# A change to a kernel

A Trainium2 kernel in raw Bass for eight cores. Each change is traced through the code before it is run; then its result is given, and at the end why.

## The inputs

From the reference program:

~~~python
D_MODEL = 1024
BATCH = 2
SEQ = 8192
DEPTH = 1
GRID_W = 64
CTX_LEN = 256
HEAD_DIM = 64
N_Q_HEADS = 8
N_KV_HEADS = 2
GQA_GROUP = N_Q_HEADS // N_KV_HEADS
WINDOW = 128
BLOCK = 128
ROPE_BASE = 10000.0
ROPE_PAIRS = HEAD_DIM // 4
N_GMLP_GROUPS = 8
GMLP_GROUP_DIM = 64
GMLP_WIDTH = N_GMLP_GROUPS * GMLP_GROUP_DIM
CHUNK = 128
FFN_HIDDEN = ((8 * D_MODEL // 3 + 255) // 256) * 256
Q_W = N_Q_HEADS * HEAD_DIM
KV_W = N_KV_HEADS * HEAD_DIM
IN_SPLITS = (Q_W, Q_W + KV_W, Q_W + 2 * KV_W, Q_W + 2 * KV_W + GMLP_WIDTH,
             Q_W + 2 * KV_W + 2 * GMLP_WIDTH, Q_W + 2 * KV_W + 2 * GMLP_WIDTH + D_MODEL)
IN_W = Q_W + 2 * KV_W + 2 * GMLP_WIDTH + 2 * D_MODEL
LN_EPS = 1e-5
NEG_INF = -1e30
DEEPNORM_ALPHA = (2 * DEPTH) ** 0.25
DEEPNORM_BETA = (8 * DEPTH) ** -0.25
kernel_name = 'hybrid_window_gqa_gmlp_dit_block'
def setup_inputs(seed: int = 0) -> dict:
    key = jax.random.key(seed)
    ks = jax.random.split(key, 21)
    f32 = jnp.float32
    def nrm(k, shape, s):
        return jax.random.normal(k, shape, f32) * s
    return {
        'x': nrm(ks[0], (BATCH, SEQ, D_MODEL), 1.0),
        'c': nrm(ks[1], (BATCH, D_MODEL), 1.0),
        'ctx': nrm(ks[2], (BATCH, CTX_LEN, D_MODEL), 1.0),
        'c_ctx': nrm(ks[3], (D_MODEL,), 1.0),
        'w_ada': nrm(ks[4], (DEPTH, D_MODEL, 6 * D_MODEL), 0.5 * D_MODEL ** -0.5),
        'b_ada': nrm(ks[5], (DEPTH, 6 * D_MODEL), 0.02),
        'w_in': nrm(ks[6], (DEPTH, D_MODEL, IN_W), D_MODEL ** -0.5),
        'attn_sink': nrm(ks[7], (DEPTH, N_Q_HEADS), 0.5),
        'gmlp_ln_g': 1.0 + nrm(ks[8], (DEPTH, GMLP_WIDTH), 0.02),
        'gmlp_ln_b': nrm(ks[9], (DEPTH, GMLP_WIDTH), 0.02),
        'w_spatial': nrm(ks[10], (DEPTH, N_GMLP_GROUPS, CHUNK, CHUNK), CHUNK ** -0.5),
        'b_spatial': 1.0 + nrm(ks[11], (DEPTH, N_GMLP_GROUPS, CHUNK), 0.02),
        'w_branch_a': nrm(ks[12], (DEPTH, Q_W, D_MODEL), Q_W ** -0.5),
        'w_branch_b': nrm(ks[13], (DEPTH, GMLP_WIDTH, D_MODEL), GMLP_WIDTH ** -0.5),
        'w_out': nrm(ks[14], (DEPTH, D_MODEL, D_MODEL), DEEPNORM_BETA * D_MODEL ** -0.5),
        'ln1_g': 1.0 + nrm(ks[15], (DEPTH, D_MODEL), 0.02),
        'ln1_b': nrm(ks[16], (DEPTH, D_MODEL), 0.02),
        'w_ffn_in': nrm(ks[17], (DEPTH, D_MODEL, 2 * FFN_HIDDEN), D_MODEL ** -0.5),
        'w_ffn_out': nrm(ks[18], (DEPTH, FFN_HIDDEN, D_MODEL), DEEPNORM_BETA * FFN_HIDDEN ** -0.5),
        'ln2_g': 1.0 + nrm(ks[19], (DEPTH, D_MODEL), 0.02),
        'ln2_b': nrm(ks[20], (DEPTH, D_MODEL), 0.02),
    }
~~~

## The kernel

This version passes the check below. Parts that the changes do not touch are left out, as marked.

~~~python
import numpy as np
from contextlib import ExitStack
import concourse.bass as bass
import concourse.mybir as mybir
from concourse.bass_utils import run_bass_kernel_spmd
F32 = mybir.dt.float32
BF16 = mybir.dt.bfloat16
AF = mybir.ActivationFunctionType
ALU = mybir.AluOpType
NCORES = 8
D = 1024
T = 2048
NT = 16
TH = 2304
# ... lines 15 to 22 left out
SEQ = 8192
# ... lines 24 to 30 left out
    def at(self, off, dtype, *shape):
        esz = 4 if dtype == F32 else 2
        n = int(np.prod(shape))
        assert off % esz == 0 and off + n * esz <= self.nbytes, ("arena overflow", off, shape)
        a = self.t[:, off // 2: (off + n * esz) // 2]
        if dtype == F32:
            a = a.bitcast(F32)
        if len(shape) == 2:
            a = a.rearrange('p (a b) -> p a b', a=shape[0])
        elif len(shape) == 3:
            a = a.rearrange('p (a b c) -> p a b c', a=shape[0], b=shape[1])
        return a
    def new(self, dtype, *shape):
        off = self.top
        self.top += (int(np.prod(shape)) * (4 if dtype == F32 else 2) + 63) // 64 * 64
        return self.at(off, dtype, *shape)
# ... lines 47 to 54 left out
def flat(ap):
    return ap.rearrange('p a b -> p (a b)')
FIRST = [('u', 0), ('q', 0), ('u', 1), ('q', 1), ('u', 2), ('q', 2), ('u', 3), ('q', 3), ('q', 4)]
GROUPS = [[('x', 1 + 4 * g + i) for i in range(4)] for g in range(4)]
GROUPS.append([('x', 0), ('x', NT + 1), ('c', 0), ('c', 1)])
COLKIND = {0: 0, 1: 0, 2: 1, 3: 1, 6: 2, 7: 2, 8: 3, 9: 3}
# ... lines 61 to 68 left out
class Front:
    def __init__(self):
        self.steps = []
# ... lines 72 to 74 left out
        self.hT = [[None] * 8 for _ in GROUPS]
        self.turned = {}
# ... lines 77 to 80 left out
        self.even = {'act': 0, 'dve': 0}
        self.rope_last = [None, None]
        self.late = [4, 5, 6, 7, 8, 9]
        self.n_issued = self.n_done = 0
        self.ring = [None, None]
        self.gvec, self.modc = [], []
    def add(self, *step):
        self.steps.append(step)
# ... lines 89 to 98 stand in the diff
    def rope(self):
        n, m, g, b0, f0, b1 = self.open_qk.pop(0)
        f1 = self.fill(b1)
        self.add('rope', n, m, g, b0, f0, b1, f1)
        self.perm.append((b1, f1))
        self.rope_last[g % 2] = (b1, f1)
        self.roped += 1
        if m < 4:
            self.q[g] = self.roped
        else:
            self.k[g] = self.roped
# ... lines 110 to 117 stand in the diff
    def vals(self, g, b, tiles=(0, 1, 2, 3)):
        f = self.fill(b) if tiles[0] == 0 else self.fills[b]
        self.add('v', g, b, f, tiles)
        for kind, ti in GROUPS[g]:
            (self.v if kind == 'x' else self.vc)[ti] = (b, f)
    def vb(self, g, i):
        b = self.u_bank()
        f = self.fill(b)
# ... lines 126 to 131 left out
    def stats(self, g, i):
        self.add('lnst', g, i)
    def rstd(self, g):
# ... lines 135 to 137 left out
    def turn(self, g, chunks, banks):
        fs = tuple(self.fill(b) for b in banks)
        self.turned[(g, chunks[0])] = (banks, fs)
        self.turned[g] = (banks[-1], fs[-1])
        self.add('turn', g, chunks, banks, fs)
    def out(self, g, chunks, banks):
        banks, fs = self.turned[(g, chunks[0])]
        self.add('out', g, chunks, banks, fs)
        for n, c in enumerate(chunks):
            if n % 2:
                self.hT[g][c] = ('free%d' % banks[n // 2], fs[n // 2])
            else:
                eng = 'act' if (c // 2) % 2 == 0 else 'dve'
                self.even[eng] += 1
                self.hT[g][c] = ('h_' + eng, self.even[eng])
# ... lines 153 to 164 stand in the diff
            self.n_issued += 1
            self.add('issue', self.late[n], n, self.ring[n % 2])
    def late_mod(self, b):
        n = self.n_done
        self.n_done += 1
        blk = self.late[n]
        f = self.fill(b)
        self.ring[n % 2] = (b, f)
        if blk in COLKIND:
            self.add('modc', blk, n, b, f)
            self.modc.append((b, f))
        else:
            self.add('gvec', blk, n, b, f)
            self.gvec.append((b, f))
# ... lines 179 to 183 left out
    def simple(self, name):
        self.add(name)
    def scores0(self, s):
        self.add('sc', 0, s)
    def group_seq(self, g):
        s = []
        for m in range(4):
# ... lines 191 to 213 stand in the diff
        n = 0
        for fn, *args in seq:
            fn(*args)
            if fn == self.rope:
                continue
            if fn == self.vb:
# ... lines 220 to 245 left out
    def build(self):
        for g in (0, 1):
            for i in range(4):
                self.stats(g, i)
            self.rstd(g)
            for i in range(4):
# ... lines 252 to 268 stand in the diff
        more(s1, 2, (self.late_mod, 6), (self.issue,))
        more(s1, 8, (self.late_mod, 7), (self.issue,))
        for i in range(4):
# ... lines 272 to 286 stand in the diff
        self.rope()
        self.rope_load(4)
        s3 = self.side_of(4, 0, 7)
        more(s3, 3, (self.late_mod, 1))
        more(s3, 7, (self.late_mod, 0))
        self.units([w for m in range(4) for w in ((self.u, m, 3), (self.vb, 3, m))], s3)
        self.qk(4, 4)
# ... lines 294 to 297 left out
        self.vals(4, self.u_bank())
        self.rope()
        assert not self.open_v and not self.open_qk
        self.before_scores = list(self.fills)
        for m in range(5):
            self.scores0(m)
# ... lines 304 to 310 stand in the diff
    steps = []
    for j in range(NT + 1):
        nxt, cur = j + 1 < NT, j < NT
        if nxt:
            steps.append(('sc', j + 1, 0))
        if cur:
            steps += [('gm', j), ('gmout', j)]
# ... lines 318 to 337 left out
class Back:
    def __init__(self, fills):
        self.steps = []
# ... lines 341 to 343 left out
        self.pairs = (0, 2, 6)
# ... lines 345 to 348 left out
    def add(self, *step):
        self.steps.append(step)
    def fill(self, b):
        self.fills[b] += 1
        return self.fills[b]
    def at(self, slot, *step):
        self.slots.setdefault(slot, []).append(step)
    def run(self, slot):
        for step in self.slots.pop(slot, []):
# ... lines 358 to 364 left out
    def gu(self, r, tg, fi):
        b0 = self.pairs[self.n_gu % len(self.pairs)]
# ... lines 367 to 374 left out
    def build(self):
        n1 = 32
        for t in range(NT):
            early = t < 12
# ... lines 379 to 407 left out
        for n, (r, tg) in enumerate(order):
            for fi in range(FG):
                u = n1 + 2 * n + fi
                self.run((u, 'x'))
                unit = self.gu(r, tg, fi)
# ... lines 413 to 429 left out
            if (r, tg) == (5, 0):
                b0 = self.pairs[self.n_gu % len(self.pairs)]
# ... lines 432 to 436 left out
    def down(self):
        tiles = []
        for t in range(NT):
            n = 2 if t < NT - 1 else 4
            banks = [(t % 4 * 2 + i) % 8 for i in range(n)]
            tiles.append([(b, self.fill(b), slice(i * D // n, (i + 1) * D // n)) for i, b in enumerate(banks)])
        return tiles
def build_nc():
    nc = bass.Bass("TRN2", target_bir_lowering=False)
    es = ExitStack()
    def din(name, shape):
        return nc.dram_tensor(name, list(shape), F32, kind="ExternalInput").ap()
# ... lines 449 to 455 stand in the diff
    wu_d = din("wu", [4, 128, 8 * 128])
    wvvb_d = din("wvvb", [128, 8 * 640])
    wc1_d = din("wc1", [8, 128, 24 * 128])
    wout_d = din("wout", [128, 8 * 1024])
    wst_d = din("wst", [128, 8 * 128])
    bsbc_d = din("bsbc", [128, 512])
    wff1_d = din("wff1", [NR, 128, 8 * 512])
# ... lines 463 to 477 left out
    A = Arena(nc, es, ARENA_BYTES)
    bank = es.enter_context(nc.psum_tensor("bank", [128, 8 * 512], F32))
    def bk(i):
        return bank[:, i * 512:(i + 1) * 512]
# ... lines 482 to 489 left out
    modc = A.new(F32, 64)
    sc = A.new(BF16, 16)
# ... lines 492 to 501 left out
    hT = A.new(BF16, 8, TH)
    h2T = hT
    RB = A.top
    RC = RB + 64 * 1024
    RD = RC + 36 * 1024
    RE = RD + 32 * 1024
# ... lines 508 to 520 left out
    dens = A.at(RF + 4096, F32, 2, 16)
    assert RF + 5120 <= RC
    wqk = A.at(RC, BF16, 5, 8, 128)
    wu = A.at(RC + 10240, BF16, 4, 8, 128)
    wvvb = A.at(RC + 18432, BF16, 8, 640)
# ... lines 526 to 532 stand in the diff
    rt1 = [A.at(RD + 28 * 1024 + i * 2048, F32, 512) for i in range(2)]
    cvec_f = A.at(RE, F32, 16)
    badac = A.at(RE + 64, F32, 64)
    g1bc = A.at(RE + 384, F32, 1024)
    RG = RE + 384 + 4096
    wring1 = [A.at(RG + i * 8192, BF16, 8, 512) for i in range(2)]
# ... lines 539 to 560 left out
    wg2 = [A.at(RD + i * 8192, BF16, 8, 512) for i in range(2)]
# ... lines 562 to 568 left out
    def mcol(kind, chunk, which):
        return modc4[:, kind, chunk, which:which + 1]
    def modcols(blk):
        lo = (COLKIND[blk] * 8 + (blk % 2) * 4) * 2
        return lo, lo + 8
    front = Front().build()
# ... lines 575 to 581 left out
    def S(name):
        if name not in handles:
            handles[name] = es.enter_context(nc.semaphore(name))
        return handles[name]
    def tile_of(g, i):
        kind, ti = GROUPS[g][i]
# ... lines 588 to 605 left out
    def _(pe):
        new = Fresh()
        def empty(b, f):
            if f > 1 and new('free%d' % b, f - 1):
                pe.wait_ge(S('free%d' % b), f - 1)
        def rows(g, k):
            name, v = front.hT[g][k]
            if new(name, v):
                pe.wait_ge(S(name), v)
        def late_mod_block(blk, w, pm):
            lo, _ = modcols(blk)
            for s in range(4):
                for k in range(8):
                    ins = pe.matmul(pm[:, lo + 2 * s:lo + 2 * s + 2], lhsT=w[:, k, s * 128:(s + 1) * 128],
                                    rhs=sc[:, k:16:8], start=(k == 0), stop=(k == 7))
            return ins
        def scores(n, j, s):
            i2 = n % 2
            ksrc, _, _, (kname, kv_) = keys(j, s)
            if n < 2:
                for b in (2 * i2, 2 * i2 + 1):
                    if new('free%d' % b, front.before_scores[b]):
                        pe.wait_ge(S('free%d' % b), front.before_scores[b])
            if new(kname, kv_):
                pe.wait_ge(S(kname), kv_)
            if new('roped', front.q[j // 4]):
                pe.wait_ge(S('roped'), front.q[j // 4])
# ... lines 633 to 639 left out
        for step in front.steps:
            kind, a = step[0], step[1:]
            if kind == 'turn':
                g, chunks, banks, fs = a
                if new('ld_ident', 16):
                    pe.wait_ge(S('ld_ident'), 16)
                for b, f in zip(banks, fs):
                    empty(b, f)
                for i in range(4):
                    if new('xn', 4 * g + i + 1):
                        pe.wait_ge(S('xn'), 4 * g + i + 1)
                    for n, c in enumerate(chunks):
                        b = banks[n // 2]
                        ins = pe.transpose(bkb(b)[:, (n % 2) * 512 + i * 128:(n % 2) * 512 + (i + 1) * 128],
# ... lines 654 to 665 stand in the diff
                empty(b, f)
                late_mod_block(blk, wring1[n % 2], bk(b)).then_inc(S('full%d' % b))
            elif kind == 'gvec':
                blk, n, b, f = a
                pe.wait_ge(S('ld_ring%d' % (n % 2)), 16 * (n // 2 + 1))
# ... lines 671 to 685 left out
            elif kind == 'qk':
                n, m, g, b, f = a
                cols = 512 if g < 4 else 256
                if new('ld_wqk%d' % m, 16):
                    pe.wait_ge(S('ld_wqk%d' % m), 16)
# ... lines 691 to 696 left out
            elif kind == 'rope':
                n, m, g, b0, f0, b1, f1 = a
                cols = 512 if g < 4 else 256
# ... lines 700 to 751 left out
        for step in attn:
# ... lines 753 to 800 left out
        for step in back.steps:
# ... lines 802 to 832 left out
            elif kind == 'gup':
                r, tg, fi, b0, f0, f1 = a
# ... lines 835 to 841 left out
                for i, f in ((0, f0), (1, f1)):
                    empty(b0 + i, f)
                    for k in range(8):
                        lo = i * 256 + fi * 128
# ... lines 846 to 848 left out
            elif kind == 'g2':
# ... lines 850 to 853 left out
                for half, f in enumerate(fs):
# ... lines 855 to 857 left out
                    ins.then_inc(S('full%d' % (b0 + half)))
# ... lines 859 to 871 left out
    def _(act):
        new = Fresh()
        def exp_of(n, j, s):
# ... lines 875 to 877 left out
            act.activation(out=flat(PT[(j % 2) * 5 + s]), in_=bk2(2 * i2), func=AF.Exp,
                           scale=0.125)._wait_ge(S('scores'), n + 1).then_inc(S('exp'))
        act.activation(out=sc, in_=cvec_f, func=AF.Silu)._wait_ge(S('ld_cvec'), 16).then_inc(S('silu'))
        n_sc = 0
        for step in front.steps:
            kind, a = step[0], step[1:]
            if kind == 'lnn':
                g, i, turned = a
                if turned and new('full%d' % turned[0], turned[1]):
                    act.wait_ge(S('full%d' % turned[0]), turned[1])
                r = row_at(g, i)
                act.activation(out=xnh[i], in_=rows_in(g, i)[0], func=AF.Identity, scale=mvr[:, r, 2:3],
                               bias=mvr[:, r, 3:4])._wait_ge(S('lnb'), g + 1).then_inc(S('xn'))
            elif kind == 'rawout':
                g, banks, fs = a
                for n in (0, 2):
                    b = banks[n]
# ... lines 895 to 908 stand in the diff
                    if (c // 2) % 2:
# ... lines 910 to 917 stand in the diff
                        parts = [(hT[:, c, 2048:2304], src[:, 0:256], 0), (hcT[:, c, :], src[:, 256:512], 1)]
                    for dst, sr, which in parts:
                        ins = act.activation(out=dst, in_=sr, func=AF.Identity, scale=mcol(1, c, which),
                                             bias=mcol(0, c, which))._wait_ge(S('full%d' % b), fs[n // 2])
                    ins.then_inc(S('free%d' % b) if n % 2 else S('h_act'))
            elif kind == 'qk':
                n, m, g, b, f = a
                cols = 512 if g < 4 else 256
# ... lines 926 to 953 left out
            elif kind == 'kc':
                b, f = a
                act.activation(out=kcT, in_=bk(b)[:, 0:CTX], func=AF.Copy)._wait_ge(S('full%d' % b), f).then_inc(S('free%d' % b))
# ... lines 957 to 960 left out
        for step in attn:
# ... lines 962 to 964 left out
        for step in back.steps:
# ... lines 966 to 978 left out
            elif kind == 'norm1':
                t, = a
                act.activation(out=wk[t % NWK], in_=wk[t % NWK], func=AF.Identity, scale=mvr[:, t % 4, 2:3],
                               bias=mvr[:, t % 4, 3:4])._wait_ge(S('nb1'), t + 1).then_inc(S('n1'))
            elif kind == 'norm2':
# ... lines 984 to 986 left out
                act.activation(out=xnb[t % 4], in_=wk[t % NWK], func=AF.Identity, scale=mvr[:, 4 + t % 4, 2:3],
                               bias=mvr[:, 4 + t % 4, 3:4])._wait_ge(S('nb2'), t + 1).then_inc(S('n2'))
            elif kind == 'hout':
# ... lines 990 to 996 left out
                for c in (1, 3, 5, 7):
                    h = h2T[:, c, g * 512:(g + 1) * 512]
                    act.activation(out=h, in_=h, func=AF.Identity, scale=mcol(3, c, 0),
                                   bias=mcol(2, c, 0)).then_inc(S('h2_act'))
            elif kind == 'guo':
                q, r, tg, fi, b0, f0, f1 = a
# ... lines 1003 to 1007 left out
        for t in range(NT):
            act.activation(out=mvr[:, t % 4, 4:5], in_=mvr[:, t % 4, 1:2], func=AF.Sqrt, bias=epst[:, 0:1],
                           scale=1.0)._wait_ge(S('ag3'), t + 1).then_inc(S('sd'))
    @block.vector
    def _(dve):
        new = Fresh()
        done = {'dve_step': 0, 'res': 0}
        def link(ins, name='dve_step'):
            done[name] += 1
            ins.then_inc(S(name))
            return done[name]
        def mod_out(blk, b, f):
            lo, hi = modcols(blk)
            if new('ld_badac', 16):
                dve.wait_ge(S('ld_badac'), 16)
            ins = dve.tensor_tensor(out=modc[:, lo:hi], in0=bk(b)[:, lo:hi], in1=badac[:, lo:hi],
                                    op=ALU.add)._wait_ge(S('full%d' % b), f)
            if COLKIND[blk] in (1, 3):
                v = link(ins)
                ins = dve.tensor_scalar(out=modc[:, lo:hi], in0=modc[:, lo:hi], scalar1=1.0, scalar2=None,
                                        op0=ALU.add)._wait_ge(S('dve_step'), v)
            ins.then_inc(S('free%d' % b))
        def band_mask(n, j, s):
# ... lines 1031 to 1033 left out
            dve.tensor_tensor(out=pt, in0=pt, in1=masks[:, mi:mi + 1, :].to_broadcast([128, 8, 128]),
                              op=ALU.mult)._wait_ge(S('exp'), n + 1).then_inc(S('right' if s else 'left'))
        def row_stats(st, mv, w, name, v, sem):
            dve.bn_stats(out=st[:, 0:6], in_=w[:, 0:512])._wait_ge(S(name), v)
            v = link(dve.bn_stats(out=st[:, 6:12], in_=w[:, 512:1024]))
            dve.bn_aggr(out=mv[:, 0:2], in_=st[:, 0:12])._wait_ge(S('dve_step'), v).then_inc(S(sem))
        for step in front.steps:
# ... lines 1041 to 1045 left out
            elif kind == 'lnrs':
                g, = a
                rs = slice(row_at(g, 0), row_at(g, 0) + 4)
                dve.scalar_tensor_tensor(out=mvr[:, rs, 3:4], in0=mvr[:, rs, 0:1], scalar=-1.0, in1=mvr[:, rs, 2:3],
                                         op0=ALU.mult, op1=ALU.mult)._wait_ge(S('lrs'), g + 1).then_inc(S('lnb'))
            elif kind == 'rawout':
                g, banks, fs = a
                for n in (1, 3):
                    b = banks[n]
# ... lines 1055 to 1068 stand in the diff
                    if (c // 2) % 2 == 0:
# ... lines 1070 to 1077 stand in the diff
                        parts = [(hT[:, c, 2048:2304], src[:, 0:256], 0), (hcT[:, c, :], src[:, 256:512], 1)]
                    for dst, sr, which in parts:
# ... lines 1080 to 1087 stand in the diff
            elif kind == 'gvec':
                blk, n, b, f = a
                which, half = BCFORM[blk]
                if new('ld_g1b', 16):
                    dve.wait_ge(S('ld_g1b'), 16)
                dst = g1bc[:, half * 512:(half + 1) * 512]
                dve.tensor_tensor(out=dst, in0=bk(b), in1=dst, op=ALU.add)._wait_ge(S('full%d' % b), f).then_inc(S('free%d' % b))
            elif kind == 'bsum':
# ... lines 1096 to 1098 left out
                dve.tensor_tensor(out=bsbc, in0=bk(7), in1=bsbc, op=ALU.add)._wait_ge(S('full7'), f).then_inc(S('free7'))
            elif kind == 'rope':
                n, m, g, b0, f0, b1, f1 = a
                cols, r, rp = 512 if g < 4 else 256, n % 2, ropet[g % 2]
# ... lines 1103 to 1106 left out
                dve.tensor_tensor(out=rt1[r][:, 0:cols], in0=bk(b0)[:, 0:cols], in1=rp[:, 0, 0:cols],
                                  op=ALU.mult)._wait_ge(S('raw'), n + 1).then_inc(S('free%d' % b0))
                dve.tensor_tensor(out=rt2[r][:, 0:cols], in0=bk(b1)[:, 0:cols], in1=rp[:, 1, 0:cols],
                                  op=ALU.mult)._wait_ge(S('full%d' % b1), f1).then_inc(S('free%d' % b1))
            elif kind == 'vnst':
# ... lines 1112 to 1115 left out
                v = link(dve.bn_stats(out=st[:, 0:6], in_=gvb[mt % 2])._wait_ge(S('free%d' % b), f))
                dve.bn_aggr(out=mv[:, 0:2], in_=st[:, 0:6])._wait_ge(S('dve_step'), v).then_inc(S('vag'))
            elif kind == 'vnn':
                mt, = a
                mv = mvr[:, 4 + mt % 2]
                dve.tensor_scalar(out=vn[:, mt, :], in0=gvb[mt % 2], scalar1=mv[:, 0:1], scalar2=mv[:, 2:3],
                                  op0=ALU.subtract, op1=ALU.mult)._wait_ge(S('vrs'), mt + 1).then_inc(S('vn'))
            elif kind == 'sc' and a[1] in (0, 2):
                band_mask(a[1], *a)
        for step in attn:
# ... lines 1126 to 1130 left out
            elif kind == 'gmout':
# ... lines 1132 to 1139 left out
                for c in range(4):
                    cs = slice(c * 128, (c + 1) * 128)
                    ins = dve.scalar_tensor_tensor(out=sbt[r][:, cs], in0=bk(b)[:, cs], scalar=glgc[:, c:c + 1],
# ... lines 1143 to 1163 left out
        for step in back.steps:
# ... lines 1165 to 1173 left out
            elif kind == 'evac':
# ... lines 1175 to 1178 left out
                for half, f in ((0, f4), (1, f5)):
                    hs = slice(half * 512, (half + 1) * 512)
# ... lines 1181 to 1211 left out
            elif kind == 'guo':
                q, r, tg, fi, b0, f0, f1 = a
# ... lines 1214 to 1231 left out
        def last_norm(t):
# ... lines 1233 to 1236 left out
            for hs in halves:
                link(dve.scalar_tensor_tensor(out=y[:, hs], in0=y[:, hs], scalar=mv[:, 0:1], in1=ln2g[:, hs],
                                              op0=ALU.subtract, op1=ALU.mult)._wait_ge(S('ag3'), t + 1))
            v = link(dve.reciprocal(out=mv[:, 2:3], in_=mv[:, 4:5])._wait_ge(S('sd'), t + 1))
            for hs in halves:
                dve.scalar_tensor_tensor(out=y[:, hs], in0=y[:, hs], scalar=mv[:, 2:3], in1=ln2b[:, hs], op0=ALU.mult,
                                         op1=ALU.add)._wait_ge(S('dve_step'), v).then_inc(S('yo'))
        for t, pieces in enumerate(down):
# ... lines 1245 to 1248 left out
            for i, (b, f, cs) in enumerate(pieces):
# ... lines 1250 to 1255 left out
                dve.tensor_tensor(out=y[:, cs], in0=bk(b)[:, 0:cs.stop - cs.start], in1=g2bc[:, cs],
                                  op=ALU.mult)._wait_ge(S('full%d' % b), f).then_inc(S('free%d' % b))
# ... lines 1258 to 1261 left out
                v = link(dve.bn_stats(out=st[:, i * 6:(i + 1) * 6], in_=y[:, cs])._wait_ge(S('res'), v))
            dve.bn_aggr(out=mvr[:, sl, 0:2], in_=st[:, 0:6 * len(pieces)])._wait_ge(S('dve_step'), v).then_inc(S('ag3'))
        last_norm(NT - 1)
    @block.gpsimd
    def _(pool):
        new = Fresh()
        done = {'pool_step': 0}
        def load(dst, src, sem):
            pool.dma_start(out=dst, in_=src, max_dma_last_dim=4096).then_inc(S(sem), 16)
        def rstd(n, mv, name, v, sem):
            done['pool_step'] += 1
            pool.tensor_scalar(out=mv[..., 4:5], in0=mv[..., 1:2], scalar1=EPS, scalar2=None,
                               op0=ALU.add)._wait_ge(S(name), v).then_inc(S('pool_step'))
            half = neghalf[:, 0:1] if n == 1 else neghalf[:, 0:n].unsqueeze(2)
# ... lines 1276 to 1295 stand in the diff
        pool.wait_ge(S('halves'), 2)
        for step in front.steps:
            kind, a = step[0], step[1:]
            if kind == 'lnrs':
                g, = a
                r = row_at(g, 0)
                rstd(4, mvr[:, r:r + 4], 'lag', 4 * (g + 1), 'lrs')
            elif kind == 'vnst':
                mt = a[0]
                rstd(1, mvr[:, 4 + mt % 2], 'vag', mt + 1, 'vrs')
            elif kind == 'issue':
# ... lines 1307 to 1313 stand in the diff
            elif kind == 'rope':
                n, m, g, b0, f0, b1, f1 = a
                cols, r = 512 if g < 4 else 256, n % 2
                dst = qT[:, m, g * 512:g * 512 + cols] if m < 4 else kT[:, g * 512:g * 512 + cols]
                if new('free%d' % b0, f0):
                    pool.wait_ge(S('free%d' % b0), f0)
                pool.tensor_tensor(out=dst, in0=rt1[r][:, 0:cols], in1=rt2[r][:, 0:cols],
                                   op=ALU.add)._wait_ge(S('free%d' % b1), f1).then_inc(S('roped'))
        for step in attn:
            kind, a = step[0], step[1:]
            if kind == 'gmout':
# ... lines 1325 to 1328 left out
                pool.tensor_tensor(out=ybT[:, :, t * 128:(t + 1) * 128], in0=sbt[t % 2].rearrange('p (a b) -> p a b', a=4),
                                   in1=guT[:, :, t * 128:(t + 1) * 128], op=ALU.mult)._wait_ge(S('gmo'), t + 1).then_inc(S('yb'))
            elif kind == 'wout':
                n, = a
                r, k, hs = n % 2, n // 2, slice((n % 2) * 512, (n % 2 + 1) * 512)
# ... lines 1334 to 1339 left out
                pool.tensor_tensor(out=woutb[:, k, hs], in0=wstage[r], in1=g1bc[:, hs],
                                   op=ALU.mult)._wait_ge(S('ld_wos%d' % r), 16 * (n // 2 + 1)).then_inc(S('wsc'))
# ... lines 1342 to 1353 left out
        for step in back.steps:
# ... lines 1355 to 1368 left out
            elif kind == 'norm1':
# ... lines 1370 to 1372 left out
                pool.tensor_tensor(out=wk[t % NWK], in0=wk[t % NWK], in1=ln1g, op=ALU.mult)._wait_ge(
# ... lines 1374 to 1381 left out
            elif kind == 'w2ld':
# ... lines 1383 to 1390 left out
                load(flat(w2[i]), wff2_d[i], 'ld_w2_%d' % i)
            elif kind == 'g2ld':
                if new('n2', NT):
                    pool.wait_ge(S('n2'), NT)
                for i in range(NWK):
                    v = 16 * len(range(i, NT, NWK))
# ... lines 1397 to 1403 stand in the diff
    @block.sync
    def _(sp):
        new = Fresh()
        def load(dst, src, sem):
            sp.dma_start(out=dst, in_=src).then_inc(S(sem), 16)
        def rope_load(g):
            cols = 512 if g < 4 else 256
            load(ropet[g % 2][:, 0, 0:cols], ropec_d[:, g * 512:g * 512 + cols], 'ld_rope%d' % (g % 2))
            load(ropet[g % 2][:, 1, 0:cols], ropes_d[:, g * 512:g * 512 + cols], 'ld_rope%d' % (g % 2))
        load(cvec_f, cvec, 'ld_cvec')
        load(badac, badac_d, 'ld_badac')
        for g in (0, 1):
# ... lines 1416 to 1425 stand in the diff
        for step in front.steps:
            kind, a = step[0], step[1:]
            if kind == 'lnn':
                g, i, _ = a
                if 2 <= g and g + 1 < len(GROUPS):
                    sp.wait_ge(S('xn'), 4 * g + i + 1)
                    load(xin[i], tile_of(g + 1, i), 'ld_x%d' % i)
            elif kind == 'ropeld':
                g, last = a
                sp.wait_ge(S('free%d' % last[0]), last[1])
# ... lines 1436 to 1441 left out
        for step in attn:
            if step[0] == 'wout':
                n = step[1]
                if n == 0:
                    vb_, vf = front.v[GROUPS[3][3][1]]
                    sp.wait_ge(S('roped'), qk_pend)
                    sp.wait_ge(S('free%d' % vb_), vf)
                elif n >= 2:
                    sp.wait_ge(S('wsc'), n - 1)
                load(wstage[n % 2], wout_d[:, n * 512:(n + 1) * 512], 'ld_wos%d' % (n % 2))
        sp.wait_ge(S('ya'), NT)
        sp.wait_ge(S('yb'), NT)
        sp.wait_ge(S('wsc'), wsc_all)
        load(ln1b, ln1b_d.rearrange('p (a b) -> p a b', a=2), 'ld_ln1')
        load(ln1g, ln1g_d, 'ld_ln1')
        for step in back.steps:
            kind, a = step[0], step[1:]
            if kind == 'wkx':
                t, = a
                if t >= NWK:
                    sp.wait_ge(S('n2'), t - NWK + 1)
                    if new('st_xmid%d' % (t % NWK), 16 * (t // NWK)):
                        sp.wait_ge(S('st_xmid%d' % (t % NWK)), 16 * (t // NWK))
# ... lines 1465 to 1484 left out
        def store(t):
            y = y0[t % NY]
            for h in range(2):
                hs = slice(h * 512, (h + 1) * 512)
# ... lines 1489 to 1497 left out
        for i in range(NY):
            for h in range(2):
                sp.wait_ge(S('st_out%d_%d' % (i, h)), 16 * len(range(i, NT, NY)))
    es.close()
    return nc
def _rope_tables(start):
    pos = np.concatenate([np.arange(start, start + T), np.arange(start - 128, start), np.arange(start + T, start + T + 128)])
    rows = (pos // 64).astype(np.float64)
    cols = (pos % 64).astype(np.float64)
# ... lines 1507 to 1527 left out
def prep_inputs(inp):
    f = lambda a: np.ascontiguousarray(np.asarray(a, dtype=np.float32))
    x = f(inp['x']); c = f(inp['c']); ctx = f(inp['ctx']); c_ctx = f(inp['c_ctx'])
    w_ada = f(inp['w_ada'])[0]; b_ada = f(inp['b_ada'])[0]; w_in = f(inp['w_in'])[0]
    sink = f(inp['attn_sink'])[0]
    glg = f(inp['gmlp_ln_g'])[0]; glb = f(inp['gmlp_ln_b'])[0]
    w_s = f(inp['w_spatial'])[0]; b_s = f(inp['b_spatial'])[0]
    w_a = f(inp['w_branch_a'])[0]; w_b = f(inp['w_branch_b'])[0]; w_out = f(inp['w_out'])[0]
    ln1g = f(inp['ln1_g'])[0]; ln1b = f(inp['ln1_b'])[0]; ln2g = f(inp['ln2_g'])[0]; ln2b = f(inp['ln2_b'])[0]
    w_ffn_in = f(inp['w_ffn_in'])[0]; w_ffn_out = f(inp['w_ffn_out'])[0]
# ... lines 1538 to 1544 stand in the diff
    qkcols = qcols + list(range(512, 640))
    def mtile(w):
        m = w.shape[1] // 128
        return np.ascontiguousarray(w.reshape(8, 128, m, 128).transpose(2, 1, 0, 3)).reshape(m, 128, 1024)
    wqk = mtile(w_in[:, qkcols])
    wu = mtile(w_in[:, 768:1280])
    wvvb = ktile(w_in[:, list(range(640, 768)) + list(range(1280, 1792))])
    wga = w_in[:, 1792:2816]
    wgb = w_in[:, 2816:3840]
    wc1 = np.zeros((8, 128, 24, 128), np.float32)
# ... lines 1555 to 1560 left out
    wc1 = wc1.reshape(8, 128, 24 * 128)
    wout_t = ktile(w_out)
# ... lines 1563 to 1568 left out
    badac = np.zeros((128, 4, 8, 2), np.float32)
    for kind, off in enumerate((0, 1024, 3072, 4096)):
        badac[:, kind, :, :] = b_ada[off:off + 1024].reshape(8, 128).T[:, :, None]
    badac = badac.reshape(128, 64)
    badabc = np.ascontiguousarray(np.broadcast_to(
# ... lines 1574 to 1583 left out
    wff1 = wff1.reshape(NR, 128, 4096)
    wff2 = wff2.reshape(NR, 128, FG * 1024)
    ident = np.eye(128, dtype=np.float32)
    perm = _perm_matrix()
    ki = np.arange(128)[:, None]
    qi = np.arange(128)[None, :]
    maskP = (ki >= qi).astype(np.float32)
# ... lines 1591 to 1597 stand in the diff
    for core in range(NCORES):
        b = core // 4
        seg = core % 4
        start = seg * T
        xhalo = np.zeros((TH, D), np.float32)
        lo = max(start - 128, 0)
        hi = min(start + T + 128, SEQ)
# ... lines 1605 to 1611 left out
        m.update(xh=xhalo, ctxb=np.ascontiguousarray(ctx[b]), cvec=cv, ropec=rc, ropes=rs, masks=np.ascontiguousarray(mk))
# ... lines 1613 to 1622 left out
    for core in range(NCORES):
# ... lines 1624 to 1627 left out
~~~

## The check

Each version is built for the chip and then run in the instruction-level simulator with its race detector on. The run must end, and the outputs must be finite and agree with the reference within bounds. A version can fail by a data race, a semaphore race, a deadlock, NaN or inf, wrong values, a read of memory that it has not written, or a refusal by the build. The simulator fills memory that was never written with NaN and refuses most reads of bytes that still belong to an earlier tile.

## Change 1, to the kernel above

~~~diff
--- before.py
+++ after.py
@@ -89,10 +89,10 @@
     def fill(self, b):
         self.fills[b] += 1
         return self.fills[b]
-    def qk(self, m, g, pairs=((0, 1), (2, 1))):
+    def qk(self, m, g, pair=None, pairs=((0, 1), (2, 1))):
         n = self.nqk
         self.nqk += 1
-        b0, b1 = pairs[n % 2]
+        b0, b1 = pair or pairs[n % 2]
         f0 = self.fill(b0)
         self.add('qk', n, m, g, b0, f0)
         self.open_qk.append((n, m, g, b0, f0, b1))
@@ -110,8 +110,8 @@
     def u_bank(self, banks=(4, 5)):
         self.nu += 1
         return banks[(self.nu - 1) % len(banks)]
-    def u(self, m, g):
-        b = self.u_bank()
+    def u(self, m, g, b=None):
+        b = self.u_bank() if b is None else b
         f = self.fill(b)
         self.add('u', m, g, b, f)
         self.gu[g] = (b, f)
@@ -153,12 +153,11 @@
     def raw_out(self, g, banks):
         _, fs = self.turned[(g, 0)]
         self.add('rawout', g, banks, fs)
-    def scale(self, g, c):
-        banks, fs = self.turned[(g, 0)]
-        self.add('scale', g, c, banks[c // 2], fs[c // 2])
-        eng = 'act' if (c // 2) % 2 == 0 else 'dve'
-        self.even[eng] += 1
-        self.hT[g][c] = ('h_' + eng, self.even[eng])
+    def chunk(self, c):
+        banks, fs = self.turned[(1, 0)]
+        self.add('chunk', c, banks[c // 2], fs[c // 2])
+        for g in (0, 1):
+            self.hT[g][c] = ('hs', c + 1)
     def issue(self):
         if self.n_issued < len(self.late):
             n = self.n_issued
@@ -191,23 +190,15 @@
             s += [(self.qk, m, g), (self.u, m, g), (self.rope,), (self.vb, g, m)]
         return s + [(self.qk, 4, g)]
     def pair_seq(self):
-        s = []
-        for kd, m in FIRST[:4]:
-            s += [(self.u if kd == 'u' else self.qk, m, g) for g in (0, 1)]
-            if kd == 'u' and m:
-                s.insert(-1, (self.rope,))
-                s.append((self.rope,))
-        s += [(self.vb, 0, 0), (self.rope,), (self.vb, 0, 1), (self.rope,)]
-        n = 2
-        for kd, m in FIRST[4:7]:
-            for g in (0, 1):
-                s += [(self.u if kd == 'u' else self.qk, m, g), (self.vb, n // 4, n % 4)]
-                if kd == 'q':
-                    s.append((self.rope,))
-                n += 1
-        s += [(self.v_first, 0), (self.qk, 3, 0), (self.v_first, 1), (self.rope,), (self.qk, 3, 1), (self.qk, 4, 0),
-              (self.rope,), (self.qk, 4, 1), (self.rope,)]
-        return s
+        def both(kd, m):
+            return [(self.u if kd == 'u' else self.qk, m, g) for g in (0, 1)]
+        r = [(self.rope,)]
+        vb = [(self.vb, n // 4, n % 4) for n in range(8)]
+        u0, q0, u1, q1, u2, q2, u3, q3, q4 = (both(kd, m) for kd, m in FIRST)
+        s = [u0[0] + (4,), u0[1] + (5,), q0[0] + ((0, 1),), q0[1] + ((2, 1),), u1[0] + (6,), u1[1] + (7,), q1[0] + ((3, 1),)]
+        s += [q1[1] + ((4, 1),)] + r + [u2[0] + (5,)] + r + [u2[1] + (6,)] + r + q2[:1] + r + q2[1:]
+        s += vb[:1] + r + vb[1:2] + r + u3[:1] + vb[2:3] + u3[1:] + vb[3:4] + q3[:1] + vb[4:5] + r + q3[1:] + vb[5:6] + r
+        return s + [(self.v_first, 0)] + q4[:1] + vb[6:7] + r + vb[7:] + q4[1:] + [(self.v_first, 1)] + r
     def v_first(self, g):
         self.vals(g, self.u_bank())
     def units(self, seq, side):
@@ -252,17 +243,15 @@
                 self.norm(g, i)
             self.turn(g, tuple(range(8)), (4, 5, 6, 7))
             self.raw_out(g, (4, 5, 6, 7))
-        for n, blk in enumerate((0, 2, 1, 3)):
-            self.add('mod0', blk, self.fill(blk))
-            if n % 2:
-                for g in (0, 1):
-                    for c in range(2 * n - 2, 2 * n + 2):
-                        self.scale(g, c)
+        early = len(self.steps)
+        self.add('first', [])
+        for c in range(8):
+            self.chunk(c)
         def more(side, n, *work):
             side.setdefault(n, []).extend(work)
-        lo, hi = ((0, 1, 2, 3), (6, 7)), ((4, 5, 6, 7), (2, 3))
-        s0 = {16: [(self.simple, 'spc')], 17: [(self.issue,)], 18: [(self.stats, 2, 0)],
-              20: [(self.stats, 2, 1)], 21: [(self.issue,)], 22: [(self.stats, 2, 2), (self.stats, 2, 3), (self.rstd, 2)],
+        lo, hi = ((0, 1, 2, 3), (6, 7)), ((4, 5, 6, 7), (3, 6))
+        s0 = {18: [(self.simple, 'spc'), (self.issue,)], 20: [(self.stats, 2, 0)], 21: [(self.stats, 2, 1), (self.issue,)],
+              22: [(self.stats, 2, 2), (self.stats, 2, 3), (self.rstd, 2)],
               24: [(self.norm, 2, 0)], 25: [(self.norm, 2, 1)], 26: [(self.norm, 2, 2)], 27: [(self.norm, 2, 3)]}
         s1 = self.side_of(3, 1, 12)
         more(s1, 1, (self.simple, 'cb'))
@@ -272,15 +261,16 @@
             more(s1, min(10 + i, 12), (self.stats, 4, i))
         more(s1, 12, (self.rstd, 4), (self.late_mod, 6), (self.issue,))
         self.units(self.pair_seq(), s0)
-        self.rope()
+        self.steps[early] = ('first', [s for s in self.steps[early + 9:] if s[0] in ('u', 'qk')][:7])
+        self.early = set(self.steps[early][1])
         self.rope_load(2)
         self.rope_load(3)
-        self.late_mod(6)
+        self.turn(2, *lo)
+        self.out(2, *lo)
+        self.turn(2, *hi)
+        self.out(2, *hi)
+        self.late_mod(7)
         self.issue()
-        self.turn(2, *lo)
-        self.turn(2, *hi)
-        self.out(2, *lo)
-        self.out(2, *hi)
         self.units(self.group_seq(2), s1)
         self.vals(2, self.u_bank())
         self.bs_sum()
@@ -304,7 +294,7 @@
             if m:
                 self.vals(3, 7, (m - 1,))
                 self.rope()
-            self.qk(m, 3, ((4, 5), (6, 5)))
+            self.qk(m, 3, pairs=((4, 5), (6, 5)))
         self.rope()
         return self
 def attention_steps():
@@ -449,7 +439,8 @@
     xh = din("xh", [TH, D])
     ctxb = din("ctxb", [CTX, D])
     cvec = din("cvec", [128, 16])
-    wada = din("wada", [12, 128, 8 * 512])
+    wada = din("wada", [8, 128, 8 * 512])
+    wadac = din("wadac", [8, 128, 16 * 128])
     badac_d = din("badac", [128, 64])
     badabc_d = din("badabc", [128, 2048])
     wqk_d = din("wqk", [5, 128, 8 * 128])
@@ -526,7 +517,7 @@
     hcT = A.at(RC + 28672, BF16, 8, CTX)
     scb = A.at(RC + 32768, BF16, 8, 128)
     wst = A.at(RC + 34816, BF16, 8, 128)
-    wring0 = [A.at(RB + i * 8192, BF16, 8, 512) for i in range(4)]
+    wring0 = [A.at(RB + i * 4096, BF16, 16, 128) for i in range(8)]
     xin = [A.at(RD + i * 4096, F32, D) for i in range(4)]
     xin1 = [A.at(RB + 32 * 1024 + i * 4096, F32, D) for i in range(4)]
     ropet = [A.at(RD + 20 * 1024 + i * 4096, F32, 2, 512) for i in range(2)]
@@ -654,12 +645,37 @@
                                            xnh[i][:, c * 128:(c + 1) * 128], ident)
                         if i == 3 and n % 2:
                             ins.then_inc(S('full%d' % b))
-            elif kind == 'mod0':
-                blk, f = a
-                pe.wait_ge(S('ld_wada%d' % blk), 16)
-                if new('silu', 1):
-                    pe.wait_ge(S('silu'), 1)
-                late_mod_block(blk, wring0[blk], bk(blk)).then_inc(S('full%d' % blk))
+            elif kind == 'first':
+                units, = a
+                for c in range(9):
+                    if c < 8:
+                        pe.wait_ge(S('ld_wadac%d' % c), 16)
+                        if new('silu', 1):
+                            pe.wait_ge(S('silu'), 1)
+                        for i in range(2):
+                            for k in range(8):
+                                ins = pe.matmul(bk(1)[:, i * 16 + 2 * c:i * 16 + 2 * c + 2], lhsT=wring0[c][:, 8 * i + k, :],
+                                                rhs=sc[:, k:16:8], start=(k == 0), stop=(k == 7))
+                        ins.then_inc(S('mod'))
+                    for unit in units if c else []:
+                        k = c - 1
+                        if unit[0] == 'u':
+                            m, g, b, f = unit[1:]
+                            w, name = wu, 'ld_wu%d' % m
+                        else:
+                            n, m, g, b, f = unit[1:]
+                            w, name = wqk, 'ld_wqk%d' % m
+                        if new(name, 16):
+                            pe.wait_ge(S(name), 16)
+                        if k == 0:
+                            empty(b, f)
+                        rows(g, k)
+                        ins = pe.matmul(bk(b), lhsT=w[:, m, k, :], rhs=hT[:, k, g * 512:(g + 1) * 512],
+                                        start=(k == 0), stop=(k == 7))
+                        if k == 7:
+                            ins.then_inc(S('full%d' % b))
+            elif step in front.early:
+                continue
             elif kind == 'modc':
                 blk, n, b, f = a
                 pe.wait_ge(S('ld_ring%d' % (n % 2)), 16 * (n // 2 + 1))
@@ -895,14 +911,6 @@
                     act.activation(out=hT[:, 2 * n:2 * n + 2, g * 512:(g + 1) * 512],
                                    in_=bkb(b).rearrange('p (a b) -> p a b', a=2),
                                    func=AF.Copy)._wait_ge(S('full%d' % b), fs[n]).then_inc(S('free%d' % b))
-            elif kind == 'scale':
-                g, c, b, f = a
-                if (c // 2) % 2 == 0:
-                    if new('free%d' % b, f):
-                        act.wait_ge(S('free%d' % b), f)
-                    h = hT[:, c, g * 512:(g + 1) * 512]
-                    act.activation(out=h, in_=h, func=AF.Identity, scale=mcol(1, c, 0),
-                                   bias=mcol(0, c, 0))._wait_ge(S('free%d' % (2 + c // 4)), 1).then_inc(S('h_act'))
             elif kind == 'out':
                 g, chunks, banks, fs = a
                 for n, c in enumerate(chunks):
@@ -910,8 +918,8 @@
                         continue
                     b = banks[n // 2]
                     src = bkb(b)[:, (n % 2) * 512:(n % 2 + 1) * 512]
-                    if new('free%d' % (2 + c // 4), 1):
-                        act.wait_ge(S('free%d' % (2 + c // 4)), 1)
+                    if new('hs', 8):
+                        act.wait_ge(S('hs'), 8)
                     if g < 4:
                         parts = [(hT[:, c, g * 512:(g + 1) * 512], src, 0)]
                     else:
@@ -1055,14 +1063,21 @@
                     dve.tensor_copy(out=hT[:, 2 * n:2 * n + 2, g * 512:(g + 1) * 512],
                                     in_=bkb(b).rearrange('p (a b) -> p a b', a=2))._wait_ge(
                                         S('full%d' % b), fs[n]).then_inc(S('free%d' % b))
-            elif kind == 'scale':
-                g, c, b, f = a
-                if (c // 2) % 2:
-                    if new('free%d' % b, f):
-                        dve.wait_ge(S('free%d' % b), f)
-                    h = hT[:, c, g * 512:(g + 1) * 512]
-                    dve.tensor_scalar(out=h, in0=h, scalar1=mcol(1, c, 0), scalar2=mcol(0, c, 0), op0=ALU.mult,
-                                      op1=ALU.add)._wait_ge(S('free%d' % (2 + c // 4)), 1).then_inc(S('h_dve'))
+            elif kind == 'chunk':
+                c, b, f = a
+                cols = modc.rearrange('p (a b) -> p a b', a=4)[:, 0:2, 2 * c:2 * c + 2]
+                bias = badac.rearrange('p (a b) -> p a b', a=4)[:, 0:2, 2 * c:2 * c + 2]
+                if new('ld_badac', 16):
+                    dve.wait_ge(S('ld_badac'), 16)
+                v = link(dve.tensor_tensor(out=cols, in0=bk(1)[:, 0:32].rearrange('p (a b) -> p a b', a=2)[:, :, 2 * c:2 * c + 2],
+                                           in1=bias, op=ALU.add)._wait_ge(S('mod'), c + 1))
+                v = link(dve.tensor_scalar(out=cols[:, 1], in0=cols[:, 1], scalar1=1.0, scalar2=None,
+                                           op0=ALU.add)._wait_ge(S('dve_step'), v))
+                if new('free%d' % b, f):
+                    dve.wait_ge(S('free%d' % b), f)
+                h = hT[:, c, 0:1024]
+                dve.tensor_scalar(out=h, in0=h, scalar1=mcol(1, c, 0), scalar2=mcol(0, c, 0), op0=ALU.mult,
+                                  op1=ALU.add)._wait_ge(S('dve_step'), v).then_inc(S('hs'))
             elif kind == 'out':
                 g, chunks, banks, fs = a
                 for n, c in enumerate(chunks):
@@ -1070,8 +1085,8 @@
                         continue
                     b = banks[n // 2]
                     src = bkb(b)[:, (n % 2) * 512:(n % 2 + 1) * 512]
-                    if new('free%d' % (2 + c // 4), 1):
-                        dve.wait_ge(S('free%d' % (2 + c // 4)), 1)
+                    if new('hs', 8):
+                        dve.wait_ge(S('hs'), 8)
                     if g < 4:
                         parts = [(hT[:, c, g * 512:(g + 1) * 512], src, 0)]
                     else:
@@ -1080,8 +1095,6 @@
                         ins = dve.tensor_scalar(out=dst, in0=sr, scalar1=mcol(1, c, which), scalar2=mcol(0, c, which),
                                                 op0=ALU.mult, op1=ALU.add)._wait_ge(S('full%d' % b), fs[n // 2])
                     ins.then_inc(S('free%d' % b) if n % 2 else S('h_dve'))
-            elif kind == 'mod0':
-                mod_out(a[0], a[0], a[1])
             elif kind == 'modc':
                 blk, n, b, f = a
                 mod_out(blk, b, f)
@@ -1276,20 +1289,23 @@
             pool.tensor_tensor(out=mv[..., 2:3], in0=mv[..., 4:5], in1=half,
                                op=ALU.pow)._wait_ge(S('pool_step'), done['pool_step']).then_inc(S(sem))
         load(ident, ident_d, 'ld_ident')
-        for blk in (0, 2, 1, 3):
-            load(flat(wring0[blk]), wada[blk], 'ld_wada%d' % blk)
+        for c in range(2):
+            load(flat(wring0[c]), wadac[c], 'ld_wadac%d' % c)
         pool.memset(neghalf, -0.5).then_inc(S('halves'))
         pool.memset(epst, EPS).then_inc(S('halves'))
         pool.memset(vaug[:, :, :, 64:66], 1.0).then_inc(S('ones'))
         pool.memset(vcaug[:, :, :, 64:66], 1.0).then_inc(S('ones'))
-        for kd, m in FIRST:
+        for n, (kd, m) in enumerate(FIRST):
             if kd == 'u':
                 load(flat(wu[:, m]), wu_d[m], 'ld_wu%d' % m)
             else:
                 load(flat(wqk[:, m]), wqk_d[m], 'ld_wqk%d' % m)
             if (kd, m) == ('q', 0):
                 load(perm, perm_d, 'ld_perm')
-            if (kd, m) == FIRST[3]:
+            if n == 3:
+                for c in range(2, 8):
+                    load(flat(wring0[c]), wadac[c], 'ld_wadac%d' % c)
+            if n == 5:
                 load(flat(wvvb), wvvb_d, 'ld_wvvb')
         pool.tensor_copy(out=scb, in_=sc[:, 0:8].unsqueeze(2).to_broadcast([128, 8, 128]))._wait_ge(
             S('silu'), 1).then_inc(S('scb'))
@@ -1307,7 +1323,7 @@
                 blk, n, ring = a
                 if ring and new('full%d' % ring[0], ring[1]):
                     pool.wait_ge(S('full%d' % ring[0]), ring[1])
-                load(flat(wring1[n % 2]), wada[blk], 'ld_ring%d' % (n % 2))
+                load(flat(wring1[n % 2]), wada[blk - 4], 'ld_ring%d' % (n % 2))
             elif kind == 'cb':
                 for dst, src in ((flat(wst), wst_d), (glbb, glb_d), (flat(masks), masks_d)):
                     load(dst, src, 'ld_cb')
@@ -1397,7 +1413,7 @@
                     if new('st_xmid%d' % i, v):
                         pool.wait_ge(S('st_xmid%d' % i), v)
                 for i in range(2):
-                    load(flat(wg2[i]), wada[10 + i], 'ld_g2w%d' % i)
+                    load(flat(wg2[i]), wada[6 + i], 'ld_g2w%d' % i)
                 for i in range(2):
                     pool.wait_ge(S('ld_g2w%d' % i), 16)
                 pool.tensor_copy(out=scb2, in_=sc[:, 0:8].unsqueeze(2).to_broadcast([128, 8, 128])).then_inc(S('scb2'))
@@ -1416,10 +1432,10 @@
             for i in range(4):
                 dst, sem, _ = rows_in(g, i)
                 load(dst, tile_of(g, i), sem)
-        sp.wait_ge(S('ld_wada3'), 16)
+        sp.wait_ge(S('ld_wadac6'), 16)
         rope_load(0)
         rope_load(1)
-        sp.wait_ge(S('ld_wqk%d' % FIRST[-1][1]), 16)
+        sp.wait_ge(S('ld_wqk%d' % FIRST[-2][1]), 16)
         for i in range(4):
             sp.wait_ge(S('xn'), i + 1)
             load(xin[i], tile_of(2, i), 'ld_x%d' % i)
@@ -1538,7 +1554,8 @@
     def ktile(w):
         n = w.shape[1]
         return np.ascontiguousarray(w.reshape(8, 128, n).transpose(1, 0, 2)).reshape(128, 8 * n)
-    wada_t = np.ascontiguousarray(w_ada.reshape(8, 128, 12, 512).transpose(2, 1, 0, 3)).reshape(12, 128, 4096)
+    wada_t = np.ascontiguousarray(w_ada.reshape(8, 128, 12, 512).transpose(2, 1, 0, 3)).reshape(12, 128, 4096)[4:]
+    wadac_t = np.ascontiguousarray(w_ada[:, 0:2048].reshape(8, 128, 2, 8, 128).transpose(3, 1, 2, 0, 4)).reshape(8, 128, 2048)
     qcols = []
     for cc in range(4):
         qcols += list(range(cc * 64, cc * 64 + 64)) + list(range((4 + cc) * 64, (4 + cc) * 64 + 64))
@@ -1591,7 +1608,7 @@
     maskN = (ki <= qi).astype(np.float32)
     zero = np.zeros((128, 128), np.float32)
     bc = lambda v: np.ascontiguousarray(np.broadcast_to(v[None, :], (128, v.shape[0])))
-    shared = dict(wada=wada_t, badac=badac, badabc=badabc, wqk=wqk, wu=wu, wvvb=wvvb, wc1=wc1, wout=wout_t,
+    shared = dict(wada=np.ascontiguousarray(wada_t), wadac=wadac_t, badac=badac, badabc=badabc, wqk=wqk, wu=wu, wvvb=wvvb, wc1=wc1, wout=wout_t,
                   wst=wst, bsbc=bsbc, wff1=wff1, wff2=wff2, ident=ident, perm=perm, esink=bc(sink),
                   glgc=np.ascontiguousarray(glg.reshape(4, 128).T), glb=bc(glb), ln1g=bc(ln1g), ln1b=bc(ln1b), ln2g=bc(ln2g), ln2b=bc(ln2b))
     in_maps = []
~~~

### Trace

1. The diff, in order.
- `qk` gains `pair`; `u` gains `b`.
- `scale` becomes `chunk(c)`, with semaphore `hs`.
- `pair_seq` is rewritten with explicit banks 0, 2, 3, 4, 5, 6, 7 and rotation bank 1.
- `mod0` steps become one `first` step plus eight `chunk` steps; turn 2 changes its banks and order; `late_mod(6)` becomes `late_mod(7)`.
- `wada` shrinks to 8 blocks; `wadac` is new, 8 blocks of [128, 2048].
- `wring0` becomes 8 tiles of 16x128 bf16.
- PE: `first` interleaves modulation matmuls in bank 1 with seven units.
- ACT: scaling leaves; `out` waits on `hs`.
- DVE: `chunk` reads bank 1 and scales 1024 columns of hT.
- Pool, SP and host: loads, waits and block indices change.

2. Are the weights laid out as read? `w_ada[:, 0:2048].reshape(8, 128, 2, 8, 128)` is (k, p, i, c, m). `.transpose(3, 1, 2, 0, 4)` gives (c, p, i, k, m), so `wring0[c][:, 8 * i + k, :]` is kind i, row block k, chunk c. Kind 0 is offset 0 and kind 1 offset 1024, as in `badac`. Each tile is 16*128*2 = 4096 bytes, and eight take 32 KiB, the old extent, ending where `xin1` starts. Late blocks 4..9 read `wada[blk - 4]`, indices 0..5; blocks 10 and 11 read `wada[6 + i]`. All agree with `[4:]`.

3. Who writes modc before use? For c=0, `cols` is columns 0:2 of kinds 0 and 1. The add writes both kinds, the second instruction waits on `dve_step` and adds 1 to kind 1, and the scaling waits on that second value. The increments come from DVE in order, so bias and scale are both written. ACT in `out` waits `hs` 8, after all chunks. The context columns (which = 1) are in the same two-column slices.

4. Is hT raw before it is scaled? Chunk c takes `turned[(1, 0)]`: banks 4..7, fill 2. `new('free%d' % b, f)` waits for the second rawout of that bank; the first came earlier from the same engine. PE `rows` then waits `hs` c+1. This access is ordered.

5. Which units are early? The first seven `u`/`qk` steps are u0 in banks 4, 5; q0 in 0, 2; u1 in 6, 7; q1[0] in 3. Bank 1 is not among them. Banks 4..7 have fill 3 and `empty` waits free 2. Banks 0, 2, 3 have fill 1 and no earlier user. Each bank holds one accumulation group, so interleaving over k clears no other group's written bits.

6. Do the `early` lookups work? `step in front.early` hashes steps; the step holding a list is `first`, which the preceding `elif` catches. The printed others hold ints, None and tuples.

7. Is there a cycle over banks or ropes? q1[1] is fill 4 of bank 4 and waits free4 at 3, the evacuation of u0[0], which ACT meets before q1[0] and q1[1]. Rope 0 follows. Ten qk steps meet ten rope steps: three by u2, one in q2, two after vb0 and vb1, two in q3, one after vb6, one last; the extra `self.rope()` is gone. Turn 2 takes banks 6, 7, then `out` frees them, then banks 3, 6 follow; bank 6 is freed by an `out` already listed. `late_mod(7)` needs free7 from the same `out`. The raw-buffer waits are left out. No cycle is seen.

8. Does PE reach the modulation matmuls without blocking DVE? Iteration c issues modulation c, increments `mod`, then does k = c-1 after waiting `hs` c. Chunk c-1 needs `mod` at c, reached one iteration earlier. At c=7 modulation 7 follows `hs` 6; at c=8 only units run, waiting `hs` 8. Progress is sound.

9. Is bank 1 ordered between PE and DVE? PE writes `bk(1)[:, i * 16 + 2 * c:...]` and DVE reads `bk(1)[:, 0:32]...[:, :, 2 * c:2 * c + 2]` after `mod` c+1. The bytes of different chunks are disjoint, but all lie in the same 2 KiB bank, on all 128 partitions.
First trip: PE finishes modulation 0 and increments `mod` to 1. `units if c else []` is empty, so PE goes on to c=1, whose waits are `ld_wadac1` and the already-met `silu`. Neither comes from DVE. Meanwhile chunk 0, released by `mod` 1, reads bank 1. Nothing orders that read against the sixteen matmuls of modulation 1.
Middle trip, c=4: before modulation 4, PE has waited `hs` 3 through `rows(g, 2)`, so chunk 2 is done. Chunk 3, released by `mod` 4, may read bank 1 during modulation 4. The early matmuls take time but are no ordering.
Last: modulation 7 follows `hs` 6, so only chunks 0..5 are done; chunk 6's read is unordered with it.

10. Does disjointness of columns excuse it? The Trainium skill, page "PSUM — Partial Sum Buffer", states that a TensorE write and a VectorE read in one bank and quadrant at once collide even at disjoint columns, with an error and wrong read data, and asks for semaphores by bank. The removed code had banks 0 to 3, one per modulation block, with DVE reading after `full`, so a written bank was finished before it was read. The new layout puts all eight chunks in one bank and drops that separation.

11. Does the later user of bank 1 add a hazard? Rope 0 fills bank 1 with f=1 and no `empty` wait, but PE has already waited `hs` 8, after all chunk reads. That place is closed.

12. Remaining reuse: is wring0 overwritten while PE reads it? The first unit evacuation waits for a `full` incremented at c=8, after modulation 7 in program order on PE, where the skill's TensorE page says matmuls complete in order. SP waits `ld_wadac6` and `ld_wqk3`, both produced by unconditional Pool loads. Both close.

13. Weighing. Layout, values, bank fills and progress hold in the printed lines. The fault that remains is bank 1: PE writes chunk c+1's modulation while DVE reads chunk c's, with no semaphore from DVE to PE between them, on each of the seven transitions and most directly from chunk 0 to chunk 1. No missing value or deadlock comes before it. The doubt is whether the detector counts two engines in one bank at disjoint columns; the check names a bank conflict as a race. The forecast is a data race on PSUM bank 1.

Verdict before the run: it fails with a data race (chance of passing: 27 in 100).

### Result

The version failed with a data race.

~~~text
PsumBankConflict: PSUM bank conflict (core 0): DVE READ(bank) and the earlier PE WRITE(bank) both use PSUM bank 1, partitions 0-31, and nothing orders them: the earlier instruction is PE instruction #96 and engine DVE is only synchronized with PE instructions through #80.
Prior Instruction I-157 :  PE Matmult out=[dt.float32@bank_set+530:[[4096, 128], [1, 2]]] in=[dt.bfloat16@arena_set+935:[[106368, 128], [8, 2]], dt.bfloat16@arena_set+27968:[[106368, 128], [1, 128]]] start_tensor_calc=False stop_tensor_calc=True tile_size=(128, 128) tile_position=(0, 0)  update:S[mod]++1
Current Instruction I-6621 : DVE TensorTensor wait:S[mod]>=1 out=[dt.float32@arena_set+400:[[53184, 128], [16, 2], [1, 2]]] in=[dt.float32@bank_set+512:[[4096, 128], [16, 2], [1, 2]], dt.float32@arena_set+45808:[[53184, 128], [16, 2], [1, 2]]] op=AluOpType.add  update:S[dve_step]++1
~~~

## Trying a fix

Step 9 found this. Offset 530 is modulation 1, kind 1 (512 + 16 + 2), PE #96; DVE's read at 512 is chunk 0, whose `mod` wait covers PE only through #80. Modulation `c` must wait for chunk `c-1`'s read, which `hs` at `c` follows.

~~~diff
--- before.py
+++ after.py
@@ -651,4 +651,6 @@
                     if c < 8:
                         pe.wait_ge(S('ld_wadac%d' % c), 16)
+                        if c and new('hs', c):
+                            pe.wait_ge(S('hs'), c)
                         if new('silu', 1):
                             pe.wait_ge(S('silu'), 1)
~~~

The scaling that raises `hs` to `c` follows chunk `c-1`'s bank read through two `dve_step` waits, so modulation `c` starts after that read on all seven transitions. No cycle arises: chunk `c-1` needs only `mod` at `c`, raised one trip earlier, and raw copies that precede it. `rows` would take the same wait anyway. The remaining risk is a second fault in the new bank order or in left-out buffer waits, which the early stop hid. Chance of passing: 77 in 100.

The patched version passed the check.

The run confirms that the wait on `hs` removes the conflict and that the new order ends with right values; the patched version was not run on a chip. It cures the fault, giving up any overlap of modulation `c` with chunk `c-1`'s add and scaling, though only the read needed ordering. The forecast's "needs only `mod` at `c`" and raw copies is false: `chunk` also waits `ld_badac` at 16, from an SP load.

## Why change 1 failed

The rule is the Trainium skill's, on its PSUM page: a TensorE write and a VectorE read in one bank and quadrant collide even at disjoint columns, so the wait goes by bank. Before the change, each `mod0` block had its own bank, read only after `full`. A chip would be harmed whenever the two overlap: the page gives a `PSUM_COLLISION` error and wrong read data. No chip run is shown.

The trace in hindsight. Step 9 decided it, and its middle and last trips recount correctly (`hs` 3 before modulation 4, `hs` 6 before modulation 7). Step 10 gave the rule that makes disjoint columns no excuse. One clause of step 13 is false: the printed check lists a data race among its failures but does not name a bank conflict.

Steps 6, 7, 11 and 12 rest partly on left-out lines: other step contents, evacuation and rope bodies, later users of RB. The result settles step 13's doubt: the detector does count one bank at disjoint columns. The patched version keeps the same bank plan for units, turns and ropes and ends in the simulator, which supports step 7. Its PE waits `hs` `c` before modulation `c`, and it still ends, which supports step 8's account of progress.

To carry over. When a change splits a modulation block into per-chunk matmuls that share a PSUM bank with a reader on another engine, check that a wait orders chunk c's read before chunk c+1's write; disjoint columns do not suffice.
